# A change to a kernel

A Trainium2 kernel in raw Bass. Each change is traced through the code before it is run; then its result is given, and at the end why.

## The inputs

From the reference program:

~~~python
D_MODEL = 2048
BATCH = 1
SEQ = 512
DEPTH = 1
DEC_BATCH = 8
DEC_SEQ = 1
PAST_LEN = 4096
PAGE_SIZE = 128
GROUP_WIDTH = D_MODEL // 4
SSD_WIDTH = GROUP_WIDTH
SSD_HEAD_DIM = 64
SSD_HEADS = SSD_WIDTH // SSD_HEAD_DIM
SSD_GROUPS = 2
SSD_STATE = 64
SSD_CONV = 4
SSD_CHUNK = 128
XBC_WIDTH = SSD_WIDTH + 2 * SSD_GROUPS * SSD_STATE
S5_WIDTH = GROUP_WIDTH
S5_CH = 16
S5_GROUPS = S5_WIDTH // S5_CH
S5_STATE = 64
SC_WIDTH = GROUP_WIDTH
SC_CONV = 3
POOL_WIDTH = GROUP_WIDTH
POOL_WINDOWS = (2, 4, 8, 16)
POOL_GROUP = POOL_WIDTH // len(POOL_WINDOWS)
POOL_HIST = max(POOL_WINDOWS) - 1
N_MEM = 256
XA_HEADS = 4
XA_HEAD_DIM = D_MODEL // XA_HEADS
D_FF = 4 * D_MODEL
EPS = 1e-6
IN_SPLIT_SIZES = (SSD_WIDTH, XBC_WIDTH, SSD_HEADS, S5_WIDTH, SC_WIDTH, SC_WIDTH, SC_WIDTH, POOL_WIDTH)
IN_WIDTH = sum(IN_SPLIT_SIZES)
kernel_name = 'hymba_ssd_s5_conv_pool_step'
~~~

The reference program's inputs, by name, type and shape:

~~~text
x_prompt: float32 [1, 512, 2048]
x_sample: float32 [8, 1, 2048]
mem_prompt: float32 [1, 256, 2048]
state_ssd_conv: float32 [1, 8, 3, 768]
state_ssd: float32 [1, 8, 8, 64, 64]
state_s5_re: float32 [1, 8, 32, 64]
state_s5_im: float32 [1, 8, 32, 64]
state_sconv: float32 [1, 8, 2, 512]
state_pool: float32 [1, 8, 15, 512]
cache_mem_k: float32 [1, 8, 256, 4, 512]
cache_mem_v: float32 [1, 8, 256, 4, 512]
norm_mix_g: float32 [1, 2048]
w_in: float32 [1, 2048, 3848]
ssd_conv_w: float32 [1, 4, 768]
ssd_conv_b: float32 [1, 768]
ssd_dt_bias: float32 [1, 8]
ssd_a_log: float32 [1, 8]
ssd_d: float32 [1, 8]
s5_lam_re: float32 [1, 32, 64]
s5_lam_im: float32 [1, 32, 64]
s5_log_dt: float32 [1, 32]
s5_b_re: float32 [1, 32, 64, 16]
s5_b_im: float32 [1, 32, 64, 16]
s5_c_re: float32 [1, 32, 16, 64]
s5_c_im: float32 [1, 32, 16, 64]
s5_d: float32 [1, 512]
s5_w_glu: float32 [1, 512, 512]
s5_b_glu: float32 [1, 512]
sc_conv_w: float32 [1, 3, 512]
pool_w: float32 [1, 4, 128, 128]
pool_scale: float32 [1, 512]
mix_out_g: float32 [1, 2048]
w_out: float32 [1, 2048, 2048]
norm_xa_g: float32 [1, 2048]
norm_mem_g: float32 [1, 2048]
w_q: float32 [1, 2048, 2048]
w_k: float32 [1, 2048, 2048]
w_v: float32 [1, 2048, 2048]
w_o: float32 [1, 2048, 2048]
norm_mlp_g: float32 [1, 2048]
w_up: float32 [1, 2048, 8192]
w_down: float32 [1, 8192, 2048]
final_norm_g: float32 [2048]
~~~

## The kernel

This version passes the check below. Parts that the changes do not touch are left out, as marked.

~~~python
from contextlib import ExitStack
import numpy as np
import concourse.bass as bass
from concourse import mybir
from concourse.alu_op_type import AluOpType as ALU
F32 = mybir.dt.float32
F32R = mybir.dt.float32r
ACT = mybir.ActivationFunctionType
AX = mybir.AxisListType
P = 128
D = 2048
KT = D // P
SEQ = 512
NS = 8
TOK = SEQ + NS
HALF = TOK // 2
NMEM = 256
GW = 512
# ... lines 19 to 21 left out
NH = 8
HD = 64
CH = 128
NC = SEQ // CH
NST = 16
XAH = 4
XAD = D // XAH
SCALE = float(XAD) ** -0.5
POOL_W = (2, 4, 8, 16)
PH = 15
C_Z, C_XBC, C_DT, C_U5, C_B, C_C, C_HV, C_POOL = 0, 512, 1280, 1288, 1800, 2312, 2824, 3336
IN_W = 3848
# ... lines 34 to 36 left out
O_IN, O_KV, O_OUT, O_Q, O_O, O_MLP = 0, 30, 38, 54, 70, 86
PI2_A = 6.28125
PI2_B = float((np.float32(2 * np.pi - PI2_A).view(np.uint32) & np.uint32(0xFFFFE000)).view(np.float32))
# ... lines 40 to 46 stand in the diff
    c = np.zeros((P, 1264), np.float32)
    c[:, 0:128] = np.eye(P)
# ... lines 49 to 71 left out
        at = self.n[k]
# ... lines 73 to 83 left out
def build(nc, io, consts_ap, outs):
    xscr = nc.dram_tensor("xscr", [P, KT, TOK], F32, kind="Internal").ap()
    uscr = nc.dram_tensor("uscr", [IN_W, TOK], F32, kind="Internal").ap()
    zscr = nc.dram_tensor("zscr", [NS, GW], F32, kind="Internal").ap()
    bscr = nc.dram_tensor("bscr", [NS, 2, P], F32, kind="Internal").ap()
    dscr = nc.dram_tensor("dscr", [128], F32, kind="Internal").ap()
    yscr = nc.dram_tensor("yscr", [NS, NH, 64], F32, kind="Internal").ap()
    base = 1152
    R_H = base
    R_A = R_H + KT * TOK * 4
    R_B = R_A + 2 * KT * TOK * 4
    R_W = R_B + 2 * KT * TOK * 4
    R_S = R_W + 10 * 4096
    here = {"at": R_S}
    def at(name, shape, off, dt=F32):
        return nc.alloc_sbuf_tensor_at(name, shape, dt, offset=off)
# ... lines 100 to 108 left out
    with ctx:
        def sem(name):
            return ctx.enter_context(nc.semaphore(name))
# ... lines 112 to 114 left out
        LO = KT * TOK * 4
        xh = at("xh", [P, KT, TOK], R_A, F32R)
        xl = at("xl", [P, KT, TOK], R_A + LO, F32R)
# ... lines 118 to 129 left out
        whi = at("whi", [P, 4, 1024], R_W + 8192, F32R)
        wlo = at("wlo", [P, 4, 1024], R_W + 8192 + 16384, F32R)
        xnat = at("xnat", [P, 5, D], R_B)
        mnat = at("mnat", [P, 2, D], R_B + 40960)
        s5nat = at("s5nat", [NS, 2, D], R_H)
        cvnat = at("cvnat", [24, 768], R_H + 16640)
        scnat = at("scnat", [16, GW], R_H + 16640 + 3072)
        plnat = at("plnat", [NS * PH, GW], R_H + 16640 + 5120)
# ... lines 138 to 142 left out
        bexp = at("bexp", [P, 2, NST, 2, 16], R_B + 4096)
        cexp = at("cexp", [P, 2, 4, 2, 64], R_B + 8192)
# ... lines 145 to 152 left out
        BU = R_B + 32768
        rot = [at(f"rot{i}", [P, 5, SEQ], BU) for i in range(1)][0]
        tab = at("tab", [P, 2, 2, SEQ], BU + 10240)
        stg = at("stg", [P, 2, TOK], BU + 18432)
# ... lines 157 to 170 left out
        gm = at("gm", [P, 2, SEQ], BU)
        tm = at("tm", [P, 3, NC, NH], BU + 4096)
        decs = at("decs", [P, 4, NC], BU + 4480)
        r64 = at("r64", [P, 160], BU + 4544)
# ... lines 175 to 181 stand in the diff
        plw = at("plw", [P, GT, P], BU + 21184)
        hst = at("hst", [P, NC + 1, GW], BU + 8128)
        pst = at("pst", [P, 4, 64], BU + 18368)
        zt = at("zt", [P, 2, TOK], BU + 21440)
        wglu = at("wglu", [P, GT, GW], BU + 25600)
        hs = at("hs", [P, 32, 64], BU + 25600)
        AT = R_A + LO
        kNh = at("kNh", [P, 2, XAD], AT)
        kTh = at("kTh", [P, 4, NMEM], AT + 4096)
        vNh = at("vNh", [P, 2, XAD], AT + 8192)
# ... lines 192 to 195 left out
        idn = small("idn", [P, P])
        ones = small("ones", [P, P])
        causal = small("causal", [P, P])
        mks = small("mks", [P, 112])
# ... lines 200 to 206 left out
        ssq = small("ssq", [P, TOK])
        sqt = small("sqt", [P, TOK])
# ... lines 209 to 228 left out
        lin = ctx.enter_context(nc.psum_tensor("lin", [P, 4, 512], F32))
        aux = ctx.enter_context(nc.psum_tensor("aux", [P, 4, 512], F32))
# ... lines 231 to 239 left out
        s.mem_in = sem("mem_in")
        s.st_in = sem("st_in")
# ... lines 242 to 246 left out
        s.w_lo = sem("w_lo")
        s.pe_unit = sem("pe_unit")
        s.tile_free = sem("tile_free")
        s.x_tr = sem("x_tr")
        s.x_ev = sem("x_ev")
        s.split_hi = sem("split_hi")
        s.split_lo = sem("split_lo")
        s.sq_done = sem("sq_done")
        s.ss_done = sem("ss_done")
        s.stat_mm = sem("stat_mm")
        s.inv_done = sem("inv_done")
# ... lines 258 to 261 left out
        s.dt_ev = sem("dt_ev")
        s.st_tr = sem("st_tr")
        s.st_ev = sem("st_ev")
        s.s5_tr = sem("s5_tr")
        s.s5_ev = sem("s5_ev")
        s.mem_tr = sem("mem_tr")
        s.mem_hi = sem("mem_hi")
        s.mem_lo = sem("mem_lo")
        s.mem_sq = sem("mem_sq")
# ... lines 271 to 273 left out
        s.s5_ask = sem("s5_ask")
# ... lines 275 to 289 left out
        s.glu_y = sem("glu_y")
# ... lines 291 to 301 left out
        s.sel_in = sem("sel_in")
# ... lines 303 to 338 left out
        s.ss_st = sem("ss_st")
        s.ss_in = sem("ss_in")
        s.ss_s = sem("ss_s")
# ... lines 342 to 345 left out
        s.h_in = sem("h_in")
        s.kh_in = sem("kh_in")
        s.vh_in = sem("vh_in")
        s.kt_tr = sem("kt_tr")
# ... lines 350 to 356 left out
        s.pv = sem("pv")
        s.o_ev = sem("o_ev")
# ... lines 359 to 373 left out
        s.so_ev = sem("so_ev")
# ... lines 375 to 385 left out
        x_in = (s.x_in0, s.x_in1, s.x_in2, s.x_in3, s.x_in4)
        pj = (s.pj0, s.pj1)
        kv_out = (s.kv0, s.kv1)
# ... lines 389 to 401 left out
        def in_row(t):
            return C_U5 + P * t if t < 20 else P * (t - 20)
        ctx.enter_context(nc.allow_non_contiguous_dma(reason="small parameters and states"))
# ... lines 405 to 412 stand in the diff
                    sp.wait_ge(s.w_hi, 4 * T + (slot - 1))
                    sp.wait_ge(s.w_lo, 4 * T + (slot - 1))
                dst = raw[:, slot % 2, :].rearrange("p (k n) -> p k n", n=shape)
                sp.dma_start(dst, src).then_inc(raw_rdy[slot % 2], 16)
            def load_pair(T, w, col, k0=0, turned=0):
                load_slots(T, w, col, range(4), k0, turned)
            def load_slots(T, w, col, slots, k0=0, turned=0):
                for slot in slots:
                    load(T, slot, kp(w)[:, bass.ds(k0 + 8 * ((slot + turned) % 2), 8), bass.ds(col + P * (slot // 2), P)], P)
# ... lines 422 to 427 stand in the diff
            dma(cvb[:], io["ssd_conv_b"].rearrange("(k p) -> p k", p=P), s.par_in)
            for j in range(3):
                dma(scw[:, :, j], io["sc_conv_w"][j].rearrange("(k p) -> p k", p=P), s.par_in)
            for i, g in enumerate(("s5_d", "s5_b_glu", "pool_scale")):
# ... lines 432 to 437 left out
            for i, g in enumerate(("s5_lam_re", "s5_lam_im")):
                for hh in range(2):
                    dma(s5p[64 * hh:64 * hh + 64, 3 + i, :], io[g].rearrange("(i h) n -> h n i", h=2)[hh], s.par_in)
# ... lines 441 to 447 stand in the diff
                load_pair(p, io["w_in"], 256 * p + C_U5)
            with sp.Fori(0, 5) as p:
                load_pair(p + 10, io["w_in"], 256 * p)
            for m, w in enumerate(("w_v", "w_k")):
# ... lines 452 to 457 left out
            def load_piece(hd, i):
                n = 16 * hd + i
                kv, b = i // NS, i % NS
                if n >= 4:
                    j = n - 4
                    if (j % 16) < NS:
                        sp.wait_ge(s.ss_ev, NS * (j // 16) + j % 16 + 1)
                    else:
                        sp.wait_ge(s.spv, NS * (j // 16) + j % 16 - NS + 1)
                else:
                    sp.wait_ge(s.split_lo, 32 + 16)
                src = io["cache_k" if kv == 0 else "cache_v"][b].rearrange("(m p) n -> p m n", p=P)
                sp.dma_start(piece[:, n % 4, :, :], src[:, :, XAD * hd:XAD * hd + XAD]).then_inc(pc_in[n % 4], 16)
# ... lines 471 to 503 left out
            sp.wait_ge(s.out_st, 16 * N_OUT)
        @block.gpsimd
        def _(pool):
            step = Steps(pool, s.pool_own)
            def lo_unit(T, slot):
                pool.wait_ge(s.w_hi, 4 * T + slot + 1)
                pool.tensor_tensor(wlo[:, slot, :], raw[:, slot % 2, :], whi[:, slot, :].bitcast(F32),
                                   ALU.subtract).then_inc(s.w_lo, 1)
# ... lines 512 to 514 left out
            def table(st):
                if st == 0:
                    pool.wait_ge(s.s5_ev, 1)
                    pool.wait_ge(s.mem_lo, KT)
                if st >= 2:
                    pool.wait_ge(s.s5_h, st - 1)
                c, sn = (tab[:, st % 2, i, :].rearrange("p (m r) -> p m r", r=32) for i in range(2))
                t = ptmp[:, :].rearrange("p (m r) -> p m r", r=32)
                hc, hs = (ehi[:, i, st, :].unsqueeze(2).to_broadcast([P, 16, 32]) for i in range(2))
                lc, ls = (elo[:, i, st, :].unsqueeze(1).to_broadcast([P, 16, 32]) for i in range(2))
                step(pool.tensor_tensor(c, hc, lc, ALU.mult))
                step(pool.tensor_tensor(t, hs, ls, ALU.mult))
                step(pool.tensor_tensor(c, c, t, ALU.subtract))
# ... lines 528 to 540 stand in the diff
                lo_turn(T)
        @block.scalar
        def _(act):
            step = Steps(act, s.act_own)
            def hi_units(first, last, T0=T_KV):
                for g in range(first, last):
                    slot, n = g % 4, 4 * T0 + g
                    act.wait_ge(raw_rdy[slot % 2], 16 * (n // 2 + 1))
# ... lines 549 to 555 stand in the diff
                    act.activation(whi[:, slot, :], raw[:, slot % 2, :], ACT.Copy).then_inc(s.w_hi, 1)
            def dma(out, in_, sm):
                act.dma_start(out, in_).then_inc(sm, 16)
            dma(idn[:], consts_ap[:, 0:128], s.cst_in)
# ... lines 560 to 564 left out
            def split_tile(n, k, src, g):
                act.activation(mov[n // KT][:, k, :], src, ACT.Copy, scale=gains[:, g, k:k + 1]).then_inc(s.split_hi, 1)
                if n >= 1:
                    act.wait_ge(s.ss_done, n)
                act.activation(sqt[:], src, ACT.Square).then_inc(s.sq_done, 1)
# ... lines 570 to 579 stand in the diff
                act.wait_ge(s.inv_done, n + 1)
# ... lines 581 to 584 left out
            act.wait_ge(s.x_tr, KT)
# ... lines 586 to 590 left out
            act.wait_ge(s.ss_done, KT)
            act.wait_ge(s.split_lo, KT)
# ... lines 593 to 598 left out
            act.wait_ge(s.s5_ask, 1)
            act.activation(s5p[:, 5, :], s5p[:, 5, :], ACT.Exp).then_inc(s.s5_act, 1)
            act.wait_ge(s.s5_ask, 2)
            act.activation(s5p[:, 0, :], sm[:, 0, :], ACT.Exp).then_inc(s.s5_act, 1)
# ... lines 603 to 629 stand in the diff
                    act.activation(dte[:, 1, :], dte[:, 1, :], ACT.Exp).then_inc(s.dt_act, 1)
                    act.activation(dtb[:, 2:3], dtb[:, 1:2], ACT.Exp).then_inc(s.dt_act, 1)
            for i in range(2):
                act.wait_ge(pj[i], 16 * 13)
# ... lines 634 to 648 left out
            for i in range(4):
# ... lines 650 to 655 stand in the diff
                               bias=dtw[:, 3, CH * c + CH - 1:CH * c + CH]).then_inc(s.dt_act, 1)
# ... lines 657 to 675 left out
            for j, rows in enumerate((sde[:, 0:8], dtw[:, 2, SEQ:TOK])):
                dma(dscr[64 * j:64 * j + 64].rearrange("(b h) -> h b", h=8), rows, s.ss_st)
            hi_units(13, 17)
            act.wait_ge(s.sc_done, 1)
# ... lines 680 to 695 stand in the diff
                    f, hd = n // NH, n % NH
                    g = hd // 4
                    dma(r64[64 * f + hd:64 * f + 64:NH, 32:160].rearrange("b (j n) -> b j n", j=2),
                        bscr[:, :, 64 * g:64 * g + 64], s.ss_in)
            for j in range(4):
                act.wait_ge(s.ea_mm, j + 1)
                if j >= 2:
                    act.wait_ge(s.cj_ev, j - 1)
# ... lines 704 to 709 stand in the diff
            for i in (2, 3):
# ... lines 711 to 721 left out
            def norm_squares(j, ready, count):
                act.wait_ge(ready, count)
                for i in range(4):
                    act.wait_ge(s.ss_done, KT + 4 * j + i)
                    act.activation(sqt[:], y[:, 4 * NORM_ORDER[j] + i, :], ACT.Square).then_inc(s.sq_done, 1)
# ... lines 727 to 781 left out
            kv_store(6)
# ... lines 783 to 795 stand in the diff
                    act.wait_ge(s.tile_free, t + (i + 1))
                    act.wait_ge(s.ss_done, n + i)
                    src = flat(h)[:, bass.ds(TOK * (m + i), TOK)]
                    act.activation(flat(mo)[:, bass.ds(TOK * (m + i), TOK)], src, ACT.Copy,
                                   scale=gains[:, g, bass.ds(m + i, 1)]).then_inc(s.split_hi, 1)
                    act.activation(sqt[:], src, ACT.Square).then_inc(s.sq_done, 1)
# ... lines 802 to 810 left out
            def store_states(part):
# ... lines 812 to 827 left out
                elif part == 2:
                    for i, n in enumerate(("s5_re", "s5_im")):
                        for hh in range(2):
                            for j in range(NS + 1):
                                dst = outs["p_" + n][:, :] if j == NS else outs["s_" + n][32 * j:32 * j + 32, :]
                                dma(dst.rearrange("(i h) n -> h n i", h=2)[hh], s5o[64 * hh:64 * hh + 64, i, :, j], s.out_st)
                else:
                    for j in range(10):
                        dst = outs["p_sconv"][j:j + 1, :] if j < 2 else outs["s_sconv"][2 * j - 3:2 * j - 2, :]
# ... lines 837 to 855 stand in the diff
                    n = 4 * hd + tt
                    if not last:
                        hi_units(W + tt, W + tt + 1, T_Q)
# ... lines 859 to 864 stand in the diff
                if not last:
                    hi_units(W + 4, W + 6, T_Q)
                act.wait_ge(s.sp_ask, hd + 1)
# ... lines 868 to 873 stand in the diff
            with act.Fori(0, 8) as p:
                hi_turn(p + (T_O + 1))
                residual_pair(2 * p, 2 * p + 3 * KT, 2 * p + O_O, mh, 4)
            root(6)
            def up_pair(c, p):
                hi_turn(16 * c + p + (T_MLP + 1))
                for i in range(2):
                    act.wait_ge(s.tile_free, 32 * c + 2 * p + (O_MLP + i + 1))
# ... lines 882 to 897 left out
            def last_pair(p):
                for i in range(2):
                    act.wait_ge(s.tile_free, 2 * p + (O_MLP + 32 * (N_CHUNK - 1) + 16 + i + 1))
                    act.wait_ge(s.ss_done, 2 * p + (4 * KT + i))
                    act.activation(sqt[:], flat(h)[:, bass.ds(TOK * (2 * p + i), TOK)], ACT.Square).then_inc(s.sq_done, 1)
# ... lines 903 to 918 left out
        def _(pe):
            step = Steps(pe, s.pe_own)
            def out_unit(T, i, half, t, hi, lo, ready, order):
                if half == 0 and not (isinstance(t, int) and t < 2):
                    pe.wait_ge(s.tile_free, t - 1)
                slot = 2 * i + half
                pe.wait_ge(s.w_lo, 4 * T + slot + 1)
                for n in range(8 * half, 8 * half + 8):
                    k = order[n]
                    if ready is not None and i == 0:
                        pe.wait_ge(ready[0], ready[1] + (n + 1))
                    wh = whi[:, slot, P * (k % 8):P * (k % 8) + P]
                    wl = wlo[:, slot, P * (k % 8):P * (k % 8) + P]
                    for part, (w, m) in enumerate(((wh, hi), (wh, lo), (wl, hi))):
                        for f in range(2):
                            mm = pe.matmul(lin[:, 2 * i + f, 0:HALF], w, m[:, k, HALF * f:HALF * f + HALF],
                                           start=(n == 0 and part == 0), stop=(n == KT - 1 and part == 2))
                mm.then_inc(s.pe_unit, 1)
            def out_tile(T, i, t, hi, lo, ready, order=range(KT)):
                for half in range(2):
                    out_unit(T, i, half, t, hi, lo, ready, order)
# ... lines 940 to 942 left out
            def statistics(n, count, bank):
                pe.wait_ge(s.ss_done, count)
                for f in range(2):
                    mm = pe.matmul(aux[:, bank + f, 0:HALF], ones[:], ssq[:, HALF * f:HALF * f + HALF],
# ... lines 947 to 966 stand in the diff
                    for f in range(2):
                        mm = pe.matmul(aux[0:NH, f, 0:HALF], w[:, kk, :], m[:, kk, HALF * f:HALF * f + HALF],
# ... lines 969 to 1004 stand in the diff
                    pe.wait_ge(s.mem_lo, KT)
                    pe.wait_ge(s.tile_free, 4)
# ... lines 1007 to 1022 left out
            def kv_units(first, last):
                for g in range(first, last):
                    b, u = g // 8, g % 8
                    if u == 0:
                        pe.wait_ge(s.tile_free, O_KV + b - 1)
                    slot = u % 4
                    pe.wait_ge(s.w_lo, 4 * T_KV + g + 1)
                    for j in range(2):
                        kk = 2 * u + j
                        wh, wl = whi[:, slot, 512 * j:512 * j + 512], wlo[:, slot, 512 * j:512 * j + 512]
                        for m in range(2):
                            for n, (a, w) in enumerate(((memh, wh), (meml, wh), (memh, wl))):
# ... lines 1035 to 1056 stand in the diff
                def prob_t(tt):
                    n = 4 * hd + tt
# ... lines 1059 to 1072 left out
                for tt in range(4):
                    if tt >= 1:
                        pe.wait_ge(s.p_exp, 4 * hd + tt)
                    for d in range(4):
                        mm = pe.matmul(aux[:, 2, 0:NMEM], q[:, f0 + d, P * tt:P * tt + P],
                                       kTh[:, d, :], start=(d == 0), stop=(d == 3))
                    mm.then_inc(s.sc2, 1)
# ... lines 1080 to 1085 stand in the diff
                pe.wait_ge(s.vh_in, 16 * hd + 16)
                for d in range(4):
# ... lines 1088 to 1090 left out
                    else:
                        pe.wait_ge(s.o_ev, k - 1)
# ... lines 1093 to 1095 left out
                    mm.then_inc(s.pv, 1)
# ... lines 1097 to 1103 left out
                for m in range(2):
# ... lines 1105 to 1110 stand in the diff
                    pe.wait_ge(pc_in[n % 4], 16 * (n // 4 + 1))
# ... lines 1112 to 1115 left out
                pe.wait_ge(s.po_ev, hd + 1)
# ... lines 1117 to 1123 stand in the diff
                        s5_out(st - 1)
# ... lines 1125 to 1138 stand in the diff
                    for k in range(4):
# ... lines 1140 to 1146 stand in the diff
                for j, row in enumerate((2, 5, 3)):
                    mm = pe.transpose(aux[:, 0, 32 * c + 8 * j:32 * c + 8 * j + 8],
                                      dtw[:, row, CH * c:CH * c + CH], idn[0:NH, 0:NH])
# ... lines 1150 to 1161 left out
            pe.wait_ge(s.sel_in, 16)
            for j in range(4):
# ... lines 1164 to 1169 left out
                pe.matmul(aux[:, 2 + j % 2, :], selG[:, j, :], dtw[:, 3, 0:SEQ], start=True, stop=True).then_inc(s.ea_mm, 1)
# ... lines 1171 to 1209 left out
            pe.wait_ge(s.inv_done, 4)
# ... lines 1211 to 1229 left out
            pe.wait_ge(s.g_pre, 8)
# ... lines 1231 to 1239 stand in the diff
            out_tile(T_Q, 0, O_Q, ah, al, (s.split_lo, 2 * KT))
# ... lines 1241 to 1246 stand in the diff
            with pe.Fori(1, 8) as p:
                pair(p + T_O, 2 * p + O_O, oh, ol)
            out_tile(T_MLP, 0, O_MLP, mh, ml, (s.split_lo, 3 * KT))
# ... lines 1250 to 1261 left out
            for k in range(KT):
# ... lines 1263 to 1268 left out
                pe.transpose(aux[0:NS, b + 1, 0:P], h[:, k, SEQ:TOK], idn[:]).then_inc(s.f_tr, 1)
        @block.vector
        def _(v):
# ... lines 1272 to 1283 left out
            def add_square(n, first):
                v.wait_ge(s.sq_done, n + 1)
                if first:
                    cp(ssq[:], sqt[:], s.ss_done)
                else:
                    tt(ssq[:], ssq[:], sqt[:], ALU.add, s.ss_done)
# ... lines 1290 to 1294 left out
            for k in range(KT + 1):
                if k < KT:
                    v.wait_ge(s.x_tr, k + 1)
                    cp(xT[:, k, 0:SEQ], aux[:, 2 * (k % 2), :])
                    cp(xT[:, k, SEQ:TOK], aux[:, 2 * (k % 2) + 1, 0:NS], s.x_ev)
                if k >= 1:
# ... lines 1301 to 1307 stand in the diff
            v.wait_ge(s.r_ready, 1)
            def evict_u(t):
# ... lines 1310 to 1317 stand in the diff
            evict_u(0)
            evict_u(1)
# ... lines 1320 to 1358 left out
            for (x1, x2, op), out in (((fr, fi, ALU.subtract), 0), ((fi, fr, ALU.add), 1)):
# ... lines 1360 to 1362 left out
                for hh in range(2):
                    ts(bexp[:, out, :, hh, :], btmp[:, 0, :, :], mks[:, 2 + hh:3 + hh])
            for c in range(2):
# ... lines 1366 to 1371 stand in the diff
                for k in range(steps):
                    n = 1 << k
                    c = ang[:, 2, k0 + k, :].unsqueeze(2).to_broadcast([P, NST, n])
# ... lines 1375 to 1381 left out
                    tt(t, i, c, ALU.mult)
# ... lines 1383 to 1390 stand in the diff
            cp(plS[:].rearrange("p a b -> p (a b)"), aux[:, 0, 208:240])
            cp(h0[:].rearrange("p c a b -> p (c a b)"), aux[:, 1, 0:256], s.st_ev)
            v.wait_ge(s.s5_tr, 1)
# ... lines 1394 to 1440 left out
            def evict_kv(b):
                v.wait_ge(s.pe_unit, 4 * (T_KV + 2 * b) + 8)
                if b >= 2:
                    v.wait_ge(kv_out[b % 2], 16 * (b // 2))
# ... lines 1445 to 1450 left out
            def softplus():
# ... lines 1452 to 1460 left out
                    ts(dt, dt, 1.0 / k, None, ALU.add)
# ... lines 1462 to 1468 stand in the diff
                        s5_y(st // 4 - 1)
# ... lines 1470 to 1523 left out
            src = aux[:, 0, 0:128].rearrange("p (c j h) -> p c j h", c=NC, j=4)
# ... lines 1525 to 1537 left out
            def pool_rows(i, w):
# ... lines 1539 to 1543 left out
                src, dst = u, a
                for d in range(i + 1):
                    sh, lo = 1 << d, PH - (w - (2 << d))
                    tt(dst[:, lo:n], src[:, lo:n], src[:, lo - sh:n - sh], ALU.add)
                    src, dst = dst, (b if dst is a else a)
# ... lines 1549 to 1612 left out
            v.wait_ge(s.ss_in, 16 * 22)
            v.wait_ge(s.ss_s, 16 * 2)
# ... lines 1615 to 1656 left out
            v.wait_ge(s.ps_tr, 1)
# ... lines 1658 to 1664 stand in the diff
                    w = bass.ds(TOK * (m + i), TOK)
                    ht = flat(h)[:, w]
                    tt(halves(ht), lin_tile(i), halves(ht), ALU.add, s.tile_free)
# ... lines 1668 to 1671 left out
                    if n is not None:
                        v.wait_ge(s.sq_done, (4 * KT if lo is None else 0) + n + (i + 1))
# ... lines 1674 to 1682 left out
            def evict_q(t):
                v.wait_ge(s.pe_unit, 4 * T_Q + 2 * t + 2)
# ... lines 1685 to 1694 left out
            for hd in range(XAH):
                last = hd == XAH - 1
                v.wait_ge(s.kt_tr, hd + 1)
                cp(kTh[:].rearrange("p (a d) m -> p a (d m)", a=2), aux[:, 0:2, :], s.kt_ev)
                for t4 in range(4):
# ... lines 1700 to 1721 left out
                    if n >= 4:
                        v.wait_ge(s.pv, 4 * hd)
# ... lines 1724 to 1730 left out
                for d in range(4):
                    k = 4 * hd + d
                    v.wait_ge(s.pv, k + 1)
# ... lines 1734 to 1804 left out
_OUT = [
# ... lines 1806 to 1814 left out
def kernel(**inputs):
# ... lines 1816 to 1818 left out
    arrays, io = {}, {}
    for name, shape in _IN.items():
        a = np.ascontiguousarray(inputs[name]).reshape(shape)
        arrays["in_" + name] = a
        io[_SHORT.get(name, name)] = nc.dram_tensor("in_" + name, shape, mybir.dt.from_np(a.dtype), kind="ExternalInput").ap()
    arrays["consts"] = constants()
    cst = nc.dram_tensor("consts", arrays["consts"].shape, F32, kind="ExternalInput").ap()
    outs = {n: nc.dram_tensor("out_" + n, shape, F32, kind="ExternalOutput").ap() for n, shape, _ in _OUT}
# ... lines 1827 to 1829 left out
~~~

## The check

Each version is built for the chip and then run in the instruction-level simulator with its race detector on. The run must end, and the outputs must be finite and agree with the reference within bounds. A version can fail by a data race, a semaphore race, a deadlock, NaN or inf, wrong values, a read of memory that it has not written, or a refusal by the build. The simulator fills memory that was never written with NaN and refuses most reads of bytes that still belong to an earlier tile.

## Change 1, to the kernel above

~~~diff
--- before.py
+++ after.py
@@ -40,7 +40,7 @@
 PI2_C = float(2 * np.pi - PI2_A - PI2_B)
 ROUND = 12582912.0
 PI_IN = 3.1415925
-S5_AT = [13 * st // 4 for st in range(16)]
+S5_AT = [4 + 3 * st for st in range(16)]
 NORM_ORDER = (1, 2, 3, 0)
 OUT_ORDER = (*range(8, 16), *range(4, 8), *range(0, 4))
 def constants():
@@ -175,7 +175,7 @@
         s64 = at("s64", [P, 2], BU + 5184)
         y64 = at("y64", [P, 32], BU + 5216)
         zs = at("zs", [P, 4, NS], BU + 5408)
-        selG = at("selG", [8, 4, P], BU + 6080)
+        selG = at("selG", [8, 4, P], BU + 23296)
         pu = at("pu", [P, 2, PH + TOK + 1], BU + 8320)
         pt = at("pt", [P, 2, PH + TOK + 1], BU + 12608)
         pt2 = at("pt2", [P, 2, PH + TOK + 1], BU + 16896)
@@ -405,8 +405,10 @@
         block = ctx.enter_context(nc.Block())
         @block.sync
         def _(sp):
-            for i in range(4):
-                sp.dma_start(xnat[:, i, :], io["x_prompt"][P * i:P * i + P, :]).then_inc(x_in[i], 16)
+            def load_tokens(c):
+                sp.dma_start(xnat[:, 0:4, 512 * c:512 * c + 512],
+                             io["x_prompt"].rearrange("(t p) n -> p t n", p=P)[:, :, 512 * c:512 * c + 512]).then_inc(x_in[c], 16)
+            load_tokens(0)
             sp.dma_start(xnat[0:NS, 4, :], io["x_sample"]).then_inc(x_in[4], 16)
             def load(T, slot, src, shape):
                 if not (isinstance(T, int) and T == 0 and slot < 2):
@@ -422,6 +424,10 @@
             def dma(out, in_, sm):
                 sp.dma_start(out, in_).then_inc(sm, 16)
             load_slots(0, io["w_in"], C_U5, (0, 1))
+            load_tokens(1)
+            load_slots(0, io["w_in"], C_U5, (2, 3))
+            load_tokens(2)
+            load_tokens(3)
             dma(dwt[:], kp(io["w_in"])[:, :, C_DT:C_DT + NH], s.par_in)
             for j in range(4):
                 dma(cvw[:, :, j], io["ssd_conv_w"][j].rearrange("(k p) -> p k", p=P), s.par_in)
@@ -441,7 +447,6 @@
             for hh in range(2):
                 dma(s5p[64 * hh:64 * hh + 64, 5, :],
                     io["s5_log_dt"].rearrange("(a i h) -> a h i", a=1, h=2)[:, hh, :].to_broadcast([64, NST]), s.par_in)
-            load_slots(0, io["w_in"], C_U5, (2, 3))
             for i in range(2):
                 sp.dma_start(mnat[:, i, :], io["mem"][P * i:P * i + P, :]).then_inc(s.mem_in, 16)
             with sp.Fori(1, 10) as p:
@@ -528,13 +533,20 @@
                 step(pool.tensor_tensor(sn, hs, lc, ALU.mult))
                 step(pool.tensor_tensor(t, hc, ls, ALU.mult))
                 step(pool.tensor_tensor(sn, sn, t, ALU.add), s.tab_rdy)
-            for T in range(2):
+            step(pool.memset(ssq[:], 0.0))
+            lo_unit(0, 0)
+            lo_unit(0, 1)
+            for k in range(KT):
+                pool.wait_ge(s.sq_done, k + 1)
+                step(pool.tensor_tensor(ssq[:], ssq[:], sqt[:], ALU.add), s.ss_done)
+                if k < 2:
+                    lo_unit(0, 2 + k)
+            for T in range(1, 4):
                 lo_turn(T)
             table(0)
-            for n in range(52):
+            table(1)
+            for n in range(8, 52):
                 lo_unit(2 + n // 4, n % 4)
-                if n == 1:
-                    table(1)
                 if n - 4 in S5_AT and S5_AT.index(n - 4) + 2 < NST:
                     table(S5_AT.index(n - 4) + 2)
             with pool.Fori(T_KV, T_END) as T:
@@ -549,7 +561,9 @@
                     act.wait_ge(s.pe_unit, n - 3)
                     act.activation(whi[:, slot, :], raw[:, slot % 2, :], ACT.Copy).then_inc(s.w_hi, 1)
             def hi_turn(T):
-                for slot in range(4):
+                hi_slots(T, range(4))
+            def hi_slots(T, slots):
+                for slot in slots:
                     act.wait_ge(raw_rdy[slot % 2], 32 * T + 16 * (slot // 2 + 1))
                     if not (isinstance(T, int) and T == 0):
                         act.wait_ge(s.pe_unit, 4 * T + (slot - 3))
@@ -570,10 +584,10 @@
             mov = {0: xh}
             act.wait_ge(s.gain_in, 16 * 6)
             for k in range(KT):
+                if k < 3:
+                    hi_slots(0, (k + 1,) if k else (0, 1))
                 act.wait_ge(s.x_ev, k + 1)
                 split_tile(k, k, xT[:, k, :], 0)
-                if k == 7:
-                    hi_turn(0)
             act.wait_ge(s.x_ev, KT)
             dma(xscr, xT[:], s.xs_st)
             def root(n):
@@ -603,27 +617,30 @@
             act.wait_ge(s.s5_ask, 3)
             act.activation(ang[:, 1, :, :], ang[:, 0, :, :], ACT.Sin).then_inc(s.s5_act, 1)
             act.activation(ang[:, 2, :, :], ang[:, 0, :, :], ACT.Sin, scale=0.5).then_inc(s.s5_act, 1)
+            hi_turn(2)
             act.wait_ge(s.mem_in, 32)
             for i in range(2):
                 step(act.activation(xnat[:, 4, :], mnat[:, i, :], ACT.Square, accum_out=rmem[:, i:i + 1]), s.mem_sq)
             act.wait_ge(s.mem_inv, 1)
             act.activation(rmem[:, 2:4], rmem[:, 2:4], ACT.Sqrt).then_inc(s.mem_r, 1)
+            hi_turn(3)
             act.wait_ge(s.s5_ev, 1)
             for k in range(KT):
                 act.wait_ge(s.mem_tr, k + 1)
                 act.activation(memh[:, k, :], aux[:, k % 2, 0:NMEM], ACT.Copy,
                                scale=gains[:, 3, k:k + 1]).then_inc(s.mem_hi, 1)
-            hi_turn(2)
             def store_u(T):
                 for t in (2 * T, 2 * T + 1):
                     act.wait_ge(s.tile_free, t + 1)
-                    dma(uscr[in_row(t):in_row(t) + P, :], stg[:, t % 2, :], pj[t % 2])
+                    src = stg[:, t % 2, :] if t >= 6 else (sqt[:], ssq[:])[t % 2]
+                    dma(uscr[in_row(t):in_row(t) + P, :], src, pj[t % 2])
             def kv_store(b):
                 act.wait_ge(s.tile_free, O_KV + b + 1)
                 dst = outs["p_mem_v" if b < 4 else "p_mem_k"].rearrange("(m p) n -> p m n", p=P)
                 dma(dst[:, :, 512 * (b % 4):512 * (b % 4) + 512], kvst[:, b % 2, :, :], kv_out[b % 2])
             for T in range(3, T_KV + 1):
-                hi_turn(T)
+                if T > 3:
+                    hi_turn(T)
                 store_u(T - 1)
                 if T == 5:
                     act.wait_ge(s.dt_ask, 1)
@@ -650,6 +667,7 @@
                 act.activation(y[:, 4 + i, :], y[:, 4 + i, :], ACT.Gelu_apprx_tanh).then_inc(s.glu_act, 1)
             act.wait_ge(s.s5_fin, 1)
             dma(wglu[:], kp(io["s5_w_glu"]), s.glu_in)
+            dma(selG[:], consts_ap[0:8, 512:1024].rearrange("k (j m) -> k j m", j=4), s.sel_in)
             act.wait_ge(s.dt_ask, 2)
             for c in range(NC):
                 act.activation(dtw[:, 4, CH * c:CH * c + CH], dtw[:, 3, CH * c:CH * c + CH], ACT.Exp, scale=-1.0,
@@ -680,16 +698,6 @@
             load_short(2)
             act.wait_ge(s.sc_done, 2)
             load_short(3)
-            kv_store(0)
-            act.wait_ge(s.glu_y, 1)
-            dma(selG[:], consts_ap[0:8, 512:1024].rearrange("k (j m) -> k j m", j=4), s.sel_in)
-            act.wait_ge(s.ss_st, 16 * 8)
-            for f in range(2):
-                rows = slice(64 * f, 64 * f + 64)
-                dma(hs[rows, :, :], io["state_ssd"].rearrange("b h (p n) -> (b h) p n", n=64)[:, 32 * f:32 * f + 32, :], s.ss_s)
-                dma(r64[rows, 0:32], zscr.rearrange("b (h p) -> (b h) p", h=NH)[:, 32 * f:32 * f + 32], s.ss_in)
-                for j in range(2):
-                    dma(s64[rows, j:j + 1], dscr[64 * j:64 * j + 64].rearrange("(p a) -> p a", a=1), s.ss_in)
             hi_units(17, 18)
             def load_rows(first, last):
                 for n in range(first, last):
@@ -704,6 +712,15 @@
                 act.activation(gm[:, j % 2, :], aux[:, 2 + j % 2, :], ACT.Exp).then_inc(s.ea_act, 1)
                 if j >= 1:
                     hi_units(17 + j, 18 + j)
+            kv_store(0)
+            act.wait_ge(s.glu_y, 1)
+            act.wait_ge(s.ss_st, 16 * 8)
+            for f in range(2):
+                rows = slice(64 * f, 64 * f + 64)
+                dma(hs[rows, :, :], io["state_ssd"].rearrange("b h (p n) -> (b h) p n", n=64)[:, 32 * f:32 * f + 32, :], s.ss_s)
+                dma(r64[rows, 0:32], zscr.rearrange("b (h p) -> (b h) p", h=NH)[:, 32 * f:32 * f + 32], s.ss_in)
+                for j in range(2):
+                    dma(s64[rows, j:j + 1], dscr[64 * j:64 * j + 64].rearrange("(p a) -> p a", a=1), s.ss_in)
             hi_units(21, 23)
             kv_store(1)
             load_rows(0, 5)
@@ -783,13 +800,17 @@
             kv_store(7)
             for i in range(2):
                 act.wait_ge(kv_out[i], 16 * 4)
+            act.wait_ge(s.split_lo, KT + 8)
+            dma(h[:, 8:16, :], xscr[:, 8:16, :], s.h_in)
             for i in range(4):
                 act.wait_ge(s.mixn, 12 + i + 1)
                 mix_hi(i)
+            act.wait_ge(s.split_lo, KT + 12)
+            dma(h[:, 4:8, :], xscr[:, 4:8, :], s.h_in)
             act.wait_ge(s.ps_ev, 1)
             dma(outs["p_ssd"].rearrange("(i q) n -> q i n", q=P), pst[:], s.ss_out)
             act.wait_ge(s.split_lo, 2 * KT)
-            dma(h[:], xscr, s.h_in)
+            dma(h[:, 0:4, :], xscr[:, 0:4, :], s.h_in)
             act.wait_ge(s.ss_out, 16 * 3)
             def residual_pair(m, n, t, mo, g):
                 for i in range(2):
@@ -837,19 +858,16 @@
                         dma(dst.rearrange("a (k p) -> p k a", p=P), scn[:, :, j:j + 1], s.out_st)
                     for b in range(NS):
                         dma(outs["s_sconv"][2 * b:2 * b + 1, :], io["state_sconv"][2 * b + 1:2 * b + 2, :], s.out_st)
+            def load_keys(hd):
+                dma(kNh[:], outs["p_mem_k"].rearrange("(m p) n -> p m n", p=P)[:, :, XAD * hd:XAD * hd + XAD], s.kh_in)
+            def load_values(hd):
+                dma(vNh[:], outs["p_mem_v"].rearrange("(m p) n -> p m n", p=P)[:, :, XAD * hd:XAD * hd + XAD], s.vh_in)
+            act.wait_ge(s.tile_free, O_Q)
+            load_keys(0)
+            load_values(0)
             for hd in range(XAH):
                 last = hd == XAH - 1
                 W = 8 * hd + 12
-                if hd >= 1:
-                    act.wait_ge(s.so_ev, hd)
-                if hd == 0:
-                    act.wait_ge(s.tile_free, O_Q)
-                for k_or_v, (dst, got) in enumerate(((kNh, s.kh_in), (vNh, s.vh_in))):
-                    src = outs["p_mem_v" if k_or_v else "p_mem_k"].rearrange("(m p) n -> p m n", p=P)
-                    if hd == 0 and k_or_v == 0:
-                        for i in range(2):
-                            act.wait_ge(kv_out[i], 16 * 4)
-                    dma(dst[:], src[:, :, XAD * hd:XAD * hd + XAD], got)
                 if last:
                     act.wait_ge(s.pe_unit, 4 * T_O)
                 for tt in range(4):
@@ -859,6 +877,9 @@
                     act.wait_ge(s.p_ask, n + 1)
                     act.activation(pr[:], aux[:, 2, 0:NMEM], ACT.Exp, scale=SCALE,
                                    bias=smx[:, 1:2], accum_out=smx[:, 2:3]).then_inc(s.p_exp, 1)
+                    if tt == 0 and not last:
+                        act.wait_ge(s.kt_tr, hd + 1)
+                        load_keys(hd + 1)
                     if last:
                         o_hi(3 * tt, 3 * tt + 3)
                 store_states(hd)
@@ -868,6 +889,8 @@
                 act.activation(prs[:], aux[0:NS, 2, 0:NMEM], ACT.Exp, scale=SCALE, bias=smx[0:NS, 5:6],
                                accum_out=smx[0:NS, 6:7]).then_inc(s.sp_exp, 1)
                 if not last:
+                    act.wait_ge(s.pv, 4 * hd + 4)
+                    load_values(hd + 1)
                     hi_units(W + 6, W + 8, T_Q)
             act.wait_ge(s.so_ev, XAH)
             o_hi(12, KT)
@@ -947,20 +970,38 @@
                                    start=True, stop=True)
                 mm.then_inc(s.stat_mm, 1)
             pe.wait_ge(s.cst_in, 16)
-            for x in x_in:
-                pe.wait_ge(x, 16)
-            for k in range(KT):
-                if k >= 2:
-                    pe.wait_ge(s.x_ev, k - 1)
-                b = 2 * (k % 2)
-                for i in range(4):
-                    pe.transpose(aux[:, b, P * i:P * i + P], xnat[:, i, P * k:P * k + P], idn[:])
-                pe.transpose(aux[:, b + 1, 0:NS], xnat[0:NS, 4, P * k:P * k + P], idn[0:NS, 0:NS]).then_inc(s.x_tr, 1)
-            out_tile(0, 0, 0, xh, xl, (s.split_lo, 0))
-            pe.wait_ge(s.x_ev, KT)
+            pe.wait_ge(x_in[4], 16)
+            for k in range(KT + 2):
+                if k < KT:
+                    if k % 4 == 0:
+                        pe.wait_ge(x_in[k // 4], 16)
+                    if k >= 2:
+                        pe.wait_ge(s.x_ev, k - 1)
+                    b = 2 * (k % 2)
+                    for i in range(4):
+                        pe.transpose(aux[:, b, P * i:P * i + P], xnat[:, i, P * k:P * k + P], idn[:])
+                    pe.transpose(aux[:, b + 1, 0:NS], xnat[0:NS, 4, P * k:P * k + P], idn[0:NS, 0:NS]).then_inc(s.x_tr, 1)
+                kk = k - 2
+                if kk == 0:
+                    pe.wait_ge(s.w_lo, 3)
+                if kk == 8:
+                    pe.wait_ge(s.w_lo, 4)
+                if kk >= 0:
+                    pe.wait_ge(s.split_lo, kk + 1)
+                    for i in range(2):
+                        slot = 2 * i + kk // 8
+                        wh = whi[:, slot, P * (kk % 8):P * (kk % 8) + P]
+                        wl = wlo[:, slot, P * (kk % 8):P * (kk % 8) + P]
+                        for part, (w, m) in enumerate(((wh, xh), (wh, xl), (wl, xh))):
+                            for f in range(2):
+                                mm = pe.matmul(lin[:, 2 * i + f, 0:HALF], w, m[:, kk, HALF * f:HALF * f + HALF],
+                                               start=(kk == 0 and part == 0), stop=(kk == KT - 1 and part == 2))
+                        if kk == 7 and i == 0:
+                            mm.then_inc(s.pe_unit, 1)
+                        if kk == 15:
+                            mm.then_inc(s.pe_unit, i + 1)
             pe.wait_ge(s.cst2_in, 48)
             statistics(0, KT, 2)
-            out_tile(0, 1, 1, xh, xl, None)
             pe.wait_ge(s.dt_lo, 1)
             for kk in range(KT):
                 for n, (w, m) in enumerate(((dwh, xh), (dwh, xl), (dwl, xh))):
@@ -969,36 +1010,6 @@
                                        start=(kk == 0 and n == 0), stop=(kk == KT - 1 and n == 2))
             mm.then_inc(s.dt_mm, 1)
             pair(1, 2, xh, xl)
-            pe.wait_ge(s.st_in, 80)
-            pe.wait_ge(s.dt_ev, 1)
-            for i in range(6):
-                pe.transpose(aux[:, 0, 24 * i:24 * i + 24], cvnat[:, P * i:P * i + P], idn[0:24, 0:24])
-            for i in range(4):
-                pe.transpose(aux[:, 0, 144 + 16 * i:160 + 16 * i], scnat[:, P * i:P * i + P], idn[0:16, 0:16])
-            for i in range(4):
-                pe.matmul(aux[:, 0, 208 + 8 * i:216 + 8 * i], plnat[:, P * i:P * i + P],
-                          mks[0:NS * PH, 16 + 8 * i:24 + 8 * i], start=True, stop=True)
-            for c in range(2):
-                for st in range(NST):
-                    mm = pe.transpose(aux[:, 1, 128 * c + 8 * st:128 * c + 8 * st + 8],
-                                      s5nat[:, c, P * st:P * st + P], idn[0:NS, 0:NS])
-            mm.then_inc(s.st_tr, 1)
-            pe.wait_ge(s.s5_ask, 4)
-            pe.wait_ge(s.inv_done, 1)
-            pe.wait_ge(s.st_ev, 1)
-            for c in range(2):
-                for f in range(4):
-                    pe.transpose(aux[:, 2 + c, P * f:P * f + P], bexp[:, c, 4 * f:4 * f + 4, :, :].rearrange("p a b c -> p (a b c)"), idn[:])
-                    mm = pe.transpose(aux[:, c, P * f:P * f + P], cexp[:, c, f, :, :].rearrange("p a b -> p (a b)"), idn[:])
-            mm.then_inc(s.s5_tr, 1)
-            pe.wait_ge(s.mem_in, 32)
-            pe.wait_ge(s.s5_ev, 1)
-            for k in range(KT):
-                if k >= 2:
-                    pe.wait_ge(s.mem_lo, k - 1)
-                for i in range(2):
-                    mm = pe.transpose(aux[:, k % 2, P * i:P * i + P], mnat[:, i, P * k:P * k + P], idn[:])
-                mm.then_inc(s.mem_tr, 1)
             def s5_in(st):
                 f, r = st // 4, 32 * (st % 4)
                 if st == 0:
@@ -1035,22 +1046,23 @@
                                 mm = pe.matmul(lin[:, 2 * (b % 2) + m, :], a[:, kk, P * m:P * m + P], w,
                                                start=(kk == 0 and n == 0), stop=(kk == KT - 1 and n == 2))
                     mm.then_inc(s.pe_unit, 1)
+            def keys(hd):
+                pe.wait_ge(s.kh_in, 16 * hd + 16)
+                if hd == 0:
+                    pe.wait_ge(s.inv_done, 6)
+                else:
+                    pe.wait_ge(s.o_ev, 4 * hd)
+                for d in range(4):
+                    for m in range(2):
+                        mm = pe.transpose(aux[:, d // 2, NMEM * (d % 2) + P * m:NMEM * (d % 2) + P * m + P],
+                                          kNh[:, m, P * d:P * d + P], idn[:])
+                mm.then_inc(s.kt_tr, 1)
             def attention(hd):
                 f0 = 4 * hd
                 def unit(w):
                     if hd < XAH - 1:
                         out_unit(T_Q + 2 * hd + 2 + w // 4, w // 2 % 2, w % 2, O_Q + 4 * hd + 4 + w // 2,
                                  ah, al, None, range(KT))
-                pe.wait_ge(s.kh_in, 16 * hd + 16)
-                if hd == 0:
-                    pe.wait_ge(s.inv_done, 6)
-                else:
-                    pe.wait_ge(s.so_ev, hd)
-                for d in range(4):
-                    for m in range(2):
-                        mm = pe.transpose(aux[:, d // 2, NMEM * (d % 2) + P * m:NMEM * (d % 2) + P * m + P],
-                                          kNh[:, m, P * d:P * d + P], idn[:])
-                mm.then_inc(s.kt_tr, 1)
                 unit(0)
                 pe.wait_ge(s.kt_ev, hd + 1)
                 pe.wait_ge(s.tile_free, O_Q + 4 * hd + 4)
@@ -1080,6 +1092,8 @@
                     for b in (2 * tt, 2 * tt + 1):
                         query_rows(b)
                     unit(1 + tt)
+                    if tt == 0 and hd >= 1:
+                        pe.wait_ge(s.so_ev, hd)
                     prob_t(tt)
                 unit(5)
                 pe.wait_ge(s.pt_ev, 4 * hd + 4)
@@ -1105,6 +1119,8 @@
                     mm = pe.transpose(aux[:, 3, 256 + 8 * m:264 + 8 * m], prs[:, P * m:P * m + P], idn[0:NS, 0:NS])
                 mm.then_inc(s.sp_tb, 1)
                 unit(7)
+                if hd < XAH - 1:
+                    keys(hd + 1)
                 pe.wait_ge(s.sp_tev, hd + 1)
                 for b in range(NS):
                     n = 16 * hd + 8 + b
@@ -1117,7 +1133,41 @@
                 for d in range(4):
                     mm = pe.transpose(aux[:, 3, 288 + 8 * d:296 + 8 * d], po[:, P * d:P * d + P], idn[0:NS, 0:NS])
                 mm.then_inc(s.so_tr, 1)
-            for n in range(52):
+            def w_in_unit(n):
+                out_unit(2 + n // 4, n // 2 % 2, n % 2, 4 + n // 2, xh, xl, None, range(KT))
+            for n in range(4):
+                w_in_unit(n)
+            pe.wait_ge(s.st_in, 80)
+            pe.wait_ge(s.dt_ev, 1)
+            for i in range(6):
+                pe.transpose(aux[:, 0, 24 * i:24 * i + 24], cvnat[:, P * i:P * i + P], idn[0:24, 0:24])
+            for i in range(4):
+                pe.transpose(aux[:, 0, 144 + 16 * i:160 + 16 * i], scnat[:, P * i:P * i + P], idn[0:16, 0:16])
+            for i in range(4):
+                pe.matmul(aux[:, 0, 208 + 8 * i:216 + 8 * i], plnat[:, P * i:P * i + P],
+                          mks[0:NS * PH, 16 + 8 * i:24 + 8 * i], start=True, stop=True)
+            for c in range(2):
+                for st in range(NST):
+                    mm = pe.transpose(aux[:, 1, 128 * c + 8 * st:128 * c + 8 * st + 8],
+                                      s5nat[:, c, P * st:P * st + P], idn[0:NS, 0:NS])
+            mm.then_inc(s.st_tr, 1)
+            pe.wait_ge(s.s5_ask, 4)
+            pe.wait_ge(s.inv_done, 1)
+            pe.wait_ge(s.st_ev, 1)
+            for c in range(2):
+                for f in range(4):
+                    pe.transpose(aux[:, 2 + c, P * f:P * f + P], bexp[:, c, 4 * f:4 * f + 4, :, :].rearrange("p a b c -> p (a b c)"), idn[:])
+                    mm = pe.transpose(aux[:, c, P * f:P * f + P], cexp[:, c, f, :, :].rearrange("p a b -> p (a b)"), idn[:])
+            mm.then_inc(s.s5_tr, 1)
+            pe.wait_ge(s.mem_in, 32)
+            pe.wait_ge(s.s5_ev, 1)
+            for k in range(KT):
+                if k >= 2:
+                    pe.wait_ge(s.mem_lo, k - 1)
+                for i in range(2):
+                    mm = pe.transpose(aux[:, k % 2, P * i:P * i + P], mnat[:, i, P * k:P * k + P], idn[:])
+                mm.then_inc(s.mem_tr, 1)
+            for n in range(4, 52):
                 if n in S5_AT:
                     st = S5_AT.index(n)
                     if st > 0:
@@ -1125,14 +1175,14 @@
                         if st % 4 == 0:
                             pe.wait_ge(s.s5_y, st // 4)
                     s5_in(st)
-                out_unit(2 + n // 4, n // 2 % 2, n % 2, 4 + n // 2, xh, xl, None, range(KT))
+                w_in_unit(n)
             s5_out(NST - 1)
-            kv_units(0, 4)
+            kv_units(0, 6)
             pe.wait_ge(s.glu_act, 4)
             pe.wait_ge(s.glu_in, 16)
             for i in range(4):
                 if i == 2:
-                    kv_units(4, 6)
+                    kv_units(6, 7)
                 if i >= 2:
                     pe.wait_ge(s.glu_sig, i - 1)
                 for f in range(2):
@@ -1140,7 +1190,7 @@
                         mm = pe.matmul(aux[:, 2 * (i % 2) + f, 0:HALF], wglu[:, k, P * i:P * i + P],
                                        y[:, 4 + k, HALF * f:HALF * f + HALF], start=(k == 0), stop=(k == 3))
                 mm.then_inc(s.glu_mm, 1)
-            kv_units(6, 14)
+            kv_units(7, 14)
             pe.wait_ge(s.glu_sig, 4)
             pe.wait_ge(s.dt_done, 1)
             for c in range(NC):
@@ -1231,9 +1281,9 @@
             for i in range(4):
                 mm = pe.transpose(aux[:, 0, P * i:P * i + P], hst[:, NC, P * i:P * i + P], idn[:])
             mm.then_inc(s.ps_tr, 1)
-            kv_units(62, 64)
             pe.wait_ge(s.y_ev, 4)
             statistics(4, KT + 16, 2)
+            kv_units(62, 64)
             pair(T_OUT, O_OUT, mixh, mixl, (s.split_lo, KT), OUT_ORDER)
             with pe.Fori(1, 8) as p:
                 pair(p + T_OUT, 2 * p + O_OUT, mixh, mixl, None, OUT_ORDER)
@@ -1241,6 +1291,7 @@
             statistics(5, 3 * KT, 2)
             out_tile(T_Q, 1, O_Q + 1, ah, al, None)
             pair(T_Q + 1, O_Q + 2, ah, al)
+            keys(0)
             for hd in range(XAH):
                 attention(hd)
             pair(T_O, O_O, oh, ol, (s.oh_lo, 0))
@@ -1301,7 +1352,7 @@
                     v.wait_ge(s.split_hi, k)
                     stt(xl[:, k - 1, :], xT[:, k - 1, :], gains[:, 0, k - 1:k], xh[:, k - 1, :].bitcast(F32),
                         ALU.mult, ALU.subtract, s.split_lo)
-                    add_square(k - 1, k == 1)
+            step.n[s.ss_done] = KT
             inverse(0, D, 2)
             v.wait_ge(s.dt_hi, 1)
             tt(dwl[:], dwt[:], dwh[:].bitcast(F32), ALU.subtract, s.dt_lo)
@@ -1310,8 +1361,10 @@
                 v.wait_ge(s.pe_unit, 2 * t + 2)
                 if t < 4:
                     out = u5[:, t, :]
+                elif t < 6:
+                    out = (sqt[:], ssq[:])[t % 2]
                 else:
-                    if t >= 6:
+                    if t >= 8:
                         v.wait_ge(pj[t % 2], 16 * ((t - 4) // 2))
                     out = stg[:, t % 2, :]
                 tt(halves(out), lin_tile(t % 2), halves(rB[:]), ALU.mult, s.tile_free)
@@ -1366,6 +1419,8 @@
                 for hh in range(2):
                     ts(cexp[:, c, :, hh, :], cnat[:, c, :, :], mks[:, hh:hh + 1], -1.0 if c else 1.0,
                        ALU.mult, ALU.mult, s.s5_ask if (c, hh) == (1, 1) else None)
+            evict_u(2)
+            evict_u(3)
             def doubling(tabl, k0, steps):
                 step(v.memset(tabl[:, 0, :, 0:1], 1.0))
                 step(v.memset(tabl[:, 1, :, 0:1], 0.0))
@@ -1383,8 +1438,8 @@
                     tt(tabl[:, 1, :, n:2 * n], tabl[:, 1, :, n:2 * n], t, ALU.add)
             doubling(elo, 0, 5)
             doubling(ehi, 5, 4)
-            evict_u(2)
-            evict_u(3)
+            evict_u(4)
+            evict_u(5)
             v.wait_ge(s.st_tr, 1)
             cp(convS[:].rearrange("p a b -> p (a b)"), aux[:, 0, 0:144])
             cp(scS[:].rearrange("p a b -> p (a b)"), aux[:, 0, 144:208])
@@ -1462,7 +1517,7 @@
                 tt(dt, dt, z, ALU.mult)
                 ts(dtr[:], dtr[:], 0.0, None, ALU.max)
                 stt(dtr[:], dt, 2.0, dtr[:], ALU.mult, ALU.add)
-            for n in range(52):
+            for n in range(4, 52):
                 if n in S5_AT:
                     st = S5_AT.index(n)
                     if st > 0 and st % 4 == 0:
@@ -1658,7 +1713,7 @@
             for g in range(2):
                 for i in (2 * g, 2 * g + 1):
                     cp(pst[:, i, :], aux[:, 0, P * i + 64 * g:P * i + 64 * g + 64], s.ps_ev if i == 3 else None)
-            v.wait_ge(s.h_in, 16)
+            v.wait_ge(s.h_in, 48)
             def residual_pair(T, m, n, lo, g):
                 for i in range(2):
                     v.wait_ge(s.pe_unit, 4 * T + (2 * i + 2))
~~~

### Trace

**Step 1. Inventory, in diff order.**
- `S5_AT` becomes 4, 7, …, 49.
- `selG` moves to BU+23296.
- Sync loads `xnat` by 512-column groups on `x_in[c]`. Weight slots 2 and 3 come earlier.
- Pool gets the `ssq` sum and `ss_done`, lo turns 1 to 3, then tables 0 and 1.
- ACT interleaves hi slots 0 to 3 with the splits and moves `hi_turn(2)` and `hi_turn(3)`. Tiles 4 and 5 are stored from `sqt` and `ssq`.
- ACT loads `selG` after `s5_fin`. The `glu_y` block goes behind the `ea` loop.
- `h` is loaded in three DMAs. K and V are prefetched per head.
- PE interleaves transposes with tiles 0 and 1, moves `keys`, the state transposes, kv units 4 to 6 and 62 to 63.
- Vector drops the first squares, sets `step.n[s.ss_done]`, and moves evictions 2 to 5.

**Step 2. Token loads.** Transpose k reads columns 128k to 128k+127. Group k//4 covers them: k=0 and 3 use group 0, k=15 uses group 3 (1536 to 2047). PE waits `x_in[k // 4]` at k=0, 4, 8, 12, and `x_in[4]` first. Each semaphore has one DMA, so 16 means landed.

**Step 3. Can the first weight slots lock up?** Sync slot 2 waits `w_hi` 1 and `w_lo` 1. ACT at k=0 runs slots 0 and 1, and Pool runs `lo_unit(0, 0)` and `lo_unit(0, 1)` before its first `sq_done` wait, so slots 2 and 3 both load. ACT takes slot 2 at k=1 and slot 3 at k=2. Pool adds square 0 (`ss_done` 1) before `lo_unit(0, 2)`, so ACT's `ss_done` wait for tile 1 is met. ACT waits `gain_in` first; the lines issuing those DMAs are left out, so their queue cannot be confirmed.

**Step 4. PE interleave.** At k=2, kk=0 waits `w_lo` 3: slots 0, 1, 2, and slots 0 and 2 are read. At kk=8, `w_lo` 4 covers slots 1 and 3. `split_lo` kk+1 is made in vector trip kk+1, which needs `x_tr` kk+2. PE has already issued transpose kk+2. At kk=14, 15 vector trips 15 and 16 serve. No cycle.

The four accumulations use separate banks, `lin[:, 2 * i + f]`, each started once at kk=0. Interleaving therefore clears no open group's bits.

**Step 5. `pe_unit` counts.** kk=7, i=0 gives 1; kk=15 gives 2, then 4. ACT overwrites T=1 slots at 1, 2, 3, 4. Slot 0 is finished at kk=7, slot 1 at value 2, slots 2 and 3 at 4. `evict_u(0)` at 2 and `evict_u(1)` at 4 match. The increment of 2 on a matmul is unusual: the Trainium skill's overview gives compute increments as 1. The update carries an amount argument, and no printed builder check rejects 2. It stays a small build risk.

**Step 6. The square sum.** Pool writes zero to `ssq`, then adds 16 squares, each ordered by `sq_done`. ACT rewrites `sqt` only after `ss_done` n. Statistics uses aux banks 2 and 3 with `x_ev` KT no longer awaited. Was tile 15 still being copied? `ss_done` 16 follows square 15, which follows `x_ev` 16. Vector continues at count 16 after `inverse(0)`, itself after `stat_mm`. The keying of `Steps.n` is only partly visible.

**Step 7. Early turns.** `hi_turn(2)` needs `pe_unit` 5 to 8, from `pair(1, 2)`. That pair needs evictions 0 and 1, already earlier on vector. Vector evicts 2 and 3 after `s5_ask` 4, then 4 and 5 after the doublings, at `pe_unit` 10 and 12. PE's first four `w_in_unit` calls give 9 to 12 before the state transposes. `hi_turn(3)` asks for 9 to 12. No printed edge makes `mem_inv` wait for Pool's table, so Pool reaches `table(0)`.

**Step 8. Tiles 4 and 5 in `sqt` and `ssq`.** Old `stg` at R_B+51200 lies inside `mnat` (R_B+40960 to R_B+57344), which is still wanted at this time. `sqt` was last read by Pool and `ssq` by statistics; both precede `stat_mm`. Eviction 6 first writes `stg`, after vector has finished the memory split. Eviction 8 waits `pj` 32, which is stores 4 and 6. All stores still total 13 per semaphore, awaited as `16 * 13` on ACT before later squares.

**Step 9. S5 schedule.** Pool at n=8 runs `table(2)` and waits `s5_h` 1; PE issued stage 0 before unit 4. In the middle, n=26 gives table 8 from `S5_AT[6]`=22. At n=47 it gives table 15, used by stage 15 at n=49. Pool's lo units are four ahead, so PE reaches each stage. Vector and PE both start at 4; work at hidden indices in the vector loop is not visible.

**Step 10. `selG`.** It covers BU+23296 to BU+25344. `plw` ends at BU+23232 and `wglu` starts at BU+25600. It overlaps `zt` (BU+21440 to BU+25600). The visible `glu_y` wait no longer precedes the `gm` writes at BU. `s5_fin` plausibly releases the S5 work area, and ACT waits `ea_mm` 4 before later work. The loads of `zt` and the scratch of the gate are left out.

**Step 11. kv units.** Units 4 and 5 now precede the gate's first matmul, and 6 precedes its third. ACT's hi units 4 to 12 are in left-out lines. Gelu itself depends only on S5 output, already issued. Units 62 and 63 now follow `y_ev` 4 and `ss_done` 32. Vector's place for `evict_kv(7)` is left out, so a cycle cannot be shown or excluded.

**Step 12. `h` in thirds.** `OUT_ORDER` with `(s.split_lo, KT)` shows splits finish 8 to 15, then 4 to 7, then 0 to 3. Waits KT+8, KT+12, 2·KT match the three slices. The last group's hi step is issued before the KT+12 wait. Vector waits 48, the full total.

**Step 13. Attention.** `load_keys(hd + 1)` waits `kt_tr` hd+1, the last read of `kNh`. `load_values` waits `pv` 4hd+4, the last read of `vNh`. The old `kv_out` 64 wait remains earlier on ACT. `keys(hd + 1)` writes banks 0 and 1 after `o_ev` 4hd+4; score transposes, `prs` and `po` use banks 2 and 3 where printed, and `so_ev` is awaited before `prob_t(0)`. The bank of the sample PV product is left out. `unit(7)` precedes `keys`, so `hi_units(W + 6, W + 8)` gets its counts.

**Step 14. Weighing.** No printed line yields a fault. The riskiest new access is eviction of tiles 4 and 5 into `sqt` and `ssq`; `stat_mm` before it and the `pj` 208 wait after it close it. The leftover risks are the hidden order of `evict_kv(7)`, the hidden hi units around the gate, and the freed `glu_y` wait. The forecast is a pass, with deadlock as the main alternative.

Verdict before the run: it passes the check (chance of passing: 70 in 100).

### Result

The version passed the check.

## Why change 1 passed

A near version failed with a data race:

~~~text
RaceCondition: Single-core race (core 0)
WRITE(stg_91) without proper synchronization with prior op READ(mnat_69) which is Activation instruction #72, but this WRITE is only synchronized with Activation instructions through #68.
Prior Instruction I-1502 : ACT Activation wait:S[mem_sq]>=1 out=[dt.float32@xnat_68_set+8192:[[10240, 128], [1, 2048]], dt.float32@rmem_155_set+1:[[8, 128], [1, 1]]] in=[dt.float32@mnat_69_set+2048:[[4096, 128], [1, 2048]], 0, 1, 0] func=ActivationFunctionType.Square  update:S[mem_sq]++1
[cut]
~~~

From that version to this one:

~~~diff
--- before.py
+++ after.py
@@ -633,5 +633,6 @@
                 for t in (2 * T, 2 * T + 1):
                     act.wait_ge(s.tile_free, t + 1)
-                    dma(uscr[in_row(t):in_row(t) + P, :], stg[:, t % 2, :], pj[t % 2])
+                    src = stg[:, t % 2, :] if t >= 6 else (sqt[:], ssq[:])[t % 2]
+                    dma(uscr[in_row(t):in_row(t) + P, :], src, pj[t % 2])
             def kv_store(b):
                 act.wait_ge(s.tile_free, O_KV + b + 1)
@@ -1361,6 +1362,8 @@
                 if t < 4:
                     out = u5[:, t, :]
+                elif t < 6:
+                    out = (sqt[:], ssq[:])[t % 2]
                 else:
-                    if t >= 6:
+                    if t >= 8:
                         v.wait_ge(pj[t % 2], 16 * ((t - 4) // 2))
                     out = stg[:, t % 2, :]
~~~

The easiest place to break is the early eviction of tiles 4 and 5. The change moves `evict_u(4)` and `evict_u(5)` ahead of `v.wait_ge(s.st_tr, 1)`, while the raw memory tokens are still in use. `stg` covers R_B+51200 to R_B+55360, wholly inside `mnat[:, 1, :]` (R_B+49152 to R_B+57344).

The near version wrote those tiles to `stg`. Its message names a WRITE of `stg` against ACT instruction #72, the Square that reads `mnat` at +2048, with the writer synchronised only through ACT #68. The writer is eviction 4 or 5: the version that passed differs only in sending those two tiles elsewhere and in dropping the `pj` wait of evictions 6 and 7, which still write `stg`.

Here `out = (sqt[:], ssq[:])[t % 2]` sends them elsewhere, and `store_u` reads the same buffers. Both are free: Pool's last read of `sqt` and PE's statistics read of `ssq` precede the end of `inverse(0, D, 2)` on Vector, if its body, which is left out, waits for `stat_mm`.

The first write of `stg` is now eviction 6, which waits `pe_unit` 14. PE gives 12 after four `w_in_unit` calls, and 14 only after the `mnat` transposes. The last of these waits `mem_lo` 14, while ACT issues its memory splits only after both squares. The lines raising `mem_lo` are left out.

`if t >= 8` fits: eviction 8 waits `pj[0]` at 32, the stores of tiles 4 and 6. The deciding rule, that a WRITE needs an ordering edge after another engine's prior READ of the same bytes, comes from the message.

The trace in hindsight. The forecast was right. Step 8 decided it: it computed the overlap of `stg` with `mnat` and found why tiles 4 and 5 need `sqt` and `ssq`. 

Some closings rested on left-out lines. Step 8's "after vector has finished the memory split" is one; the printed `pe_unit` 14 wait supports it through PE. Step 10's "plausibly releases" is a guess, and steps 3, 9, 11 and 13 name unseen lines.

The pass settles, for the simulator, the doubts over the `pe_unit` increment of 2, the `gain_in` order, the place of `evict_kv(7)`, the hi units around the gate, and the freed `glu_y` wait. It says nothing about these on a chip (not run).

To carry over. When an eviction moves earlier in a kernel with fixed SBUF offsets, compute the byte range of its destination and list who still reads those bytes at the new place. If the destination changes, check that the store reads the new buffer and that the reuse wait starts at the right tile.
